# A change to a kernel

A Trainium2 kernel in raw Bass. Each change is traced through the code before it is run; then its result is given, and at the end why.

## The inputs

From the reference program:

~~~python
D_MODEL = 2048
BATCH = 1
SEQ = 256
DEPTH = 2
MEM_LEN = 256
HEAD_DIM = 128
RET_HEADS = 4
RET_WIDTH = RET_HEADS * HEAD_DIM
RET_CHUNK = 128
MLA_HEADS = 4
MLA_NOPE = 128
MLA_ROPE = 64
MLA_V = 128
MLA_Q_RANK = 384
MLA_KV_RANK = 128
MLA_WIDTH = MLA_HEADS * MLA_V
ATTN_BLOCK = 128
MLSTM_HEADS = 4
MLSTM_WIDTH = MLSTM_HEADS * HEAD_DIM
MLSTM_CHUNK = 128
CONV_WIDTH = 4
MEM_HEADS = 4
MEM_WIDTH = MEM_HEADS * HEAD_DIM
MIX_WIDTH = RET_WIDTH + MLA_WIDTH + MLSTM_WIDTH + MEM_WIDTH
ROPE_THETA = 10000.0
LN_EPS = 1e-5
RMS_EPS = 1e-6
DEEPNORM_ALPHA = (2 * DEPTH) ** 0.25
DEEPNORM_BETA = (8 * DEPTH) ** -0.25
IN_SPLITS = (RET_WIDTH, RET_WIDTH, RET_WIDTH,
             MLA_Q_RANK, MLA_KV_RANK, MLA_ROPE,
             MLSTM_WIDTH, MLSTM_WIDTH, MLSTM_WIDTH,
             MLSTM_HEADS, MLSTM_HEADS,
             MEM_WIDTH,
             MIX_WIDTH)
IN_WIDTH = sum(IN_SPLITS)
kernel_name = "hymba_ret_mla_mlstm_deepnorm"
_drawn_inputs = setup_inputs
def setup_inputs(seed: int = 0) -> dict:
    key = jax.random.key(seed)
    ks = jax.random.split(key, 24)
    f32 = jnp.float32
    def nrm(k, shape, std):
        return jax.random.normal(k, shape, f32) * std
    def gain(k, shape):
        return 1.0 + 0.02 * jax.random.normal(k, shape, f32)
    L = DEPTH
    return {
        "x": nrm(ks[0], (BATCH, SEQ, D_MODEL), 1.0),
        "mem": nrm(ks[1], (BATCH, MEM_LEN, D_MODEL), 1.0),
        "positions": jnp.tile(jnp.arange(SEQ, dtype=jnp.int32)[None, :], (BATCH, 1)),
        "w_in": nrm(ks[2], (L, D_MODEL, IN_WIDTH), D_MODEL ** -0.5),
        "ret_norm_g": gain(ks[3], (L, RET_WIDTH)),
        "mla_q_norm_g": gain(ks[4], (L, MLA_Q_RANK)),
        "mla_w_uq": nrm(ks[5], (L, MLA_Q_RANK, MLA_HEADS * (MLA_NOPE + MLA_ROPE)), MLA_Q_RANK ** -0.5),
        "mla_kv_norm_g": gain(ks[6], (L, MLA_KV_RANK)),
        "mla_w_ukv": nrm(ks[7], (L, MLA_KV_RANK, MLA_HEADS * (MLA_NOPE + MLA_V)), MLA_KV_RANK ** -0.5),
        "ml_conv_w": nrm(ks[8], (L, CONV_WIDTH, MLSTM_WIDTH), CONV_WIDTH ** -0.5),
        "ml_conv_b": nrm(ks[9], (L, MLSTM_WIDTH), 0.02),
        "ml_w_q": nrm(ks[10], (L, MLSTM_HEADS, HEAD_DIM, HEAD_DIM), HEAD_DIM ** -0.5),
        "ml_w_k": nrm(ks[11], (L, MLSTM_HEADS, HEAD_DIM, HEAD_DIM), HEAD_DIM ** -0.5),
        "ml_i_bias": nrm(ks[12], (L, MLSTM_HEADS), 0.1),
        "ml_f_bias": jnp.linspace(3.0, 6.0, MLSTM_HEADS, dtype=f32)[None, :] + nrm(ks[13], (L, MLSTM_HEADS), 0.1),
        "ml_skip": gain(ks[14], (L, MLSTM_WIDTH)),
        "ml_norm_g": gain(ks[15], (L, MLSTM_WIDTH)),
        "w_mem_kv": nrm(ks[16], (L, D_MODEL, 2 * MEM_WIDTH), D_MODEL ** -0.5),
        "w_out": nrm(ks[17], (L, MIX_WIDTH, D_MODEL), DEEPNORM_BETA * MIX_WIDTH ** -0.5),
        "ln_g": gain(ks[18], (L, D_MODEL)),
        "ln_b": nrm(ks[19], (L, D_MODEL), 0.02),
    }
def setup_inputs(seed=0):
    import zlib
    import numpy as np
    out = dict(_drawn_inputs(seed))
    spreads = {}
    factors = {'mem': 3.695,
     'ret_norm_g': 8.0,
     'mla_q_norm_g': 8.0,
     'mla_kv_norm_g': 8.0,
     'ml_conv_b': 8.0,
     'ml_i_bias': 64.0,
     'ml_skip': 23.343,
     'ml_norm_g': 8.0,
     'w_mem_kv': 3.553}
    for name, (base, spread) in spreads.items():
        noise = np.random.default_rng([zlib.crc32(name.encode()), seed]).standard_normal(out[name].shape)
        drawn = base * np.exp(spread * noise) if base else spread * noise
        out[name] = __import__('jax').numpy.asarray(drawn.astype(out[name].dtype))
    for name, factor in factors.items():
        out[name] = (out[name] * factor).astype(out[name].dtype)
    return out
~~~

## The kernel

This version passes the check below. Parts that the changes do not touch are left out, as marked.

~~~python
from contextlib import ExitStack
import numpy as np
import concourse.bass as bass
from concourse import mybir
F32 = mybir.dt.float32
F32R = mybir.dt.float32r
I32 = mybir.dt.int32
ALU = mybir.AluOpType
ACT = mybir.ActivationFunctionType
AX = mybir.AxisListType
P = 128
DEPTH = 2
D_MODEL = 2048
SEQ = 256
MEM_LEN = 256
HEADS = 4
HD = 128
NOPE, ROT = 128, 64
QRANK, KVRANK = 384, 128
TAPS = 4
NT = SEQ // P
KT = D_MODEL // P
# ... lines 23 to 140 left out
for _h in range(HEADS):
# ... lines 142 to 145 left out
    _put(DVE_AT, (161, 164, 173, 176)[_h], "mla_max", _h)
    _put(DVE_AT, (165, 168, 177, 180)[_h], "mla_norm", _h)
    _put(DVE_AT, (166, 169, 178, 181)[_h], "turn_head", "mla", _h)
for _s, *_step in [
# ... lines 150 to 160 left out
        (117, "ml_weigh", 0), (118, "ml_weigh", 1), (124, "ml_weigh", 2), (126, "ml_weigh", 3), (126, "skip", 0),
        (127, "ml_out", 0), (128, "ml_out", 1), (132, "ml_out", 2), (134, "ml_out", 3),
# ... lines 163 to 168 stand in the diff
        (194, "mla_out", 0), (204, "mla_out", 1),
        (193, "ret_weigh", 0), (195, "ret_weigh", 1), (203, "ret_weigh", 2), (205, "ret_weigh", 3),
# ... lines 171 to 177 left out
TURN_COLS = {n: 6 * P if n == "rot" or n[:3] == "mla" else 4 * SEQ for n in TURNS}
# ... lines 179 to 222 left out
    def __init__(self, sem, per_layer, before=0, step=1):
        self.sem, self.per_layer, self.before, self.step = sem, per_layer, before, step
    def at(self, layer, i):
        return layer * (self.per_layer * self.step) + (self.before + i + 1) * self.step
def build_trunk(nc, a, out):
    ctx = ExitStack()
    with ctx:
        def sb(name, shape, dt=F32):
            return ctx.enter_context(nc.sbuf_tensor(name, shape, dt))
        def signal(name, per_layer, before=0, step=1):
            return Signal(ctx.enter_context(nc.semaphore(name)), per_layer, before, step)
        mv, rstd = sb("mv", [P, 8, 2]), sb("rstd", [P, 8])
        ln_stats, nmax = sb("ln_stats", [P, NT, NOUT, 6]), sb("nmax", [P, 2, 2])
        with nc.sbuf_tensor("Xr", [P, 4096], F32R) as Xr:
# ... lines 237 to 240 left out
        with nc.sbuf_tensor("gb0", [P, 2 * D_MODEL], F32) as gb0_place:
            pass
        mm = sb("mm", [P, KT, 2, MEM_LEN], F32R)
        mh, ml = mm[:, :, 0, :], mm[:, :, 1, :]
        with nc.sbuf_tensor("Yr", [P, 3328], F32R) as Yr:
            pass
        Y = sb("Y", [P, KT * SEQ])
        raw = sb("raw", [P, RAW, 2 * 512])
        hi, lo = sb("hi", [P, RING, 512], F32R), sb("lo", [P, RING, 512], F32R)
        const = sb("const", [P, NCONST])
        ident_buf = sb("ident", [P, P])
        def both(i, size):
            with nc.sbuf_tensor(f"B{i}r", [P, 4 * SEQ], F32R) as same_place:
                pass
            return sb(f"B{i}", [P, size]), same_place
        row_of = {i: both(i, 4 * SEQ) for i in (1, 2, 4, 5, 6, 7, 8, 9)}
        row_of[0] = both(0, NT * HEADS * (HD + 1))
        cols, stats = sb("cols", [P, NCOLS]), sb("stats", [P, 8, 6])
        row_of[3] = both(3, 4 * (SEQ + PAD))
# ... lines 260 to 268 stand in the diff
            pass
        probT = sb("probT", [P, 2, 512])
        tmp = sb("tmp", [P, 512])
        cos, sin = sb("cos", [P, NT, FR + FM]), sb("sin", [P, 2, NT, FR + FM])
        small = sb("small", [P, NT, SMALL])
        rsum, rinv = sb("rsum", [P, 2, 2]), sb("rinv", [P, 2, 2])
        sumsq, rms = sb("sumsq", [P, 3, NT]), sb("rms", [P, 2, NT])
        den = sb("den", [P, 2, NT])
        ln_mv = sb("ln_mv", [P, NT, 2])
        ln_nmu, ln_rstd, ln_shift = sb("ln_nmu", [P, NT]), sb("ln_rstd", [P, NT]), sb("ln_shift", [P, NT])
        half = sb("half", [P, 8])
        pos = sb("pos", [P, NT], I32)
        warm = sb("warm", [P, 1])
        gb0 = gb0_place[:, :].rearrange("p (a n) -> p a n", a=2)
        xT0 = Y[:, :].rearrange("p (j w) -> p j w", j=8)
        memT = [B[i][:, 0:4 * SEQ] for i in range(4)]
        turn1 = B[4][:, 0:NT * (FR + FM)].rearrange("p (i f) -> p i f", i=NT)
        whole = B[4][:, 512:512 + 2 * NT * (FR + FM)].rearrange("p (a i f) -> p a i f", a=2, i=NT)
        angle = B[5][:, 0:2 * NT * (FR + FM)].rearrange("p (a i f) -> p a i f", a=2, i=NT)
        heads = lambda buf: buf[:, 0:1024].rearrange("p (h t) -> p h t", h=HEADS)
        tokens = lambda buf: buf[:, 0:1024].rearrange("p (i w) -> p i w", i=NT)
        mKT, cQT = (heads(Br[0]), heads(Br[8])), (heads(Br[2]), heads(Br[5]))
        mV = (tokens(Br[1]), tokens(Br[9]))
        lv1 = B[0][:, 0:NT * HEADS * (HD + 1)].rearrange("p (i h e) -> p i h e", i=NT, h=HEADS)
        mlaV, memo, rkT = tokens(B[1]), heads(B[2]), heads(B[3])
        LX = B[3][:, 0:4 * (SEQ + PAD)].rearrange("p (j t) -> p j t", j=4)
        qk = B[3][:, 0:512].rearrange("p (h d) -> p h d", h=HEADS)
        xcT = mls = B[4][:, 0:1024].rearrange("p (h t) -> p h t", h=HEADS)
        lqT = B[5][:, 0:1024].rearrange("p (h t) -> p h t", h=HEADS)
        cell = B[5][:, 0:1024].rearrange("p (i w) -> p i w", i=NT)
        lw = B[6][:, 0:1024].rearrange("p (q h e) -> p q h e", q=2, h=HEADS)
# ... lines 300 to 309 stand in the diff
        wukvp = tuple(b[:, :].rearrange("p (h v e) -> p h v e", h=HEADS, v=2) for b in (Br[1], Yr[:, 0:1024]))
        ckvp = pTl[:, 0, 0:SEQ], pTl[:, 0, SEQ:2 * SEQ]
# ... lines 312 to 315 left out
        yT = Y[:, :].rearrange("p (k t) -> p k t", k=KT)
        junk = tmp
        turn_from = {"c": B[7][:, 0:1024], "cell": B[5][:, 0:1024], "rq": Y[:, 1024:2048], "rk": Y[:, 2048:3072],
                     "ret": Y[:, 0:1024]}
        squares = {"c": B[8][:, 0:1024], "cell": B[6][:, 0:1024], "rq": Y[:, 0:1024], "rk": Y[:, 3072:4096],
                   "ret": B[7][:, 0:1024]}
        turn_to = {"c": B[7][:, 0:1024], "cell": B[5][:, 0:1024], "rq": B[0][:, 0:1024], "rk": B[8][:, 0:1024],
                   "ret": B[8][:, 0:1024]}
        squares["rot"], turn_to["rot"] = B[3][:, 0:6 * P], B[8][:, 0:6 * P]
        rot_blocks = turn_to["rot"].rearrange("p (a n r) -> p n a r", a=4, n=6)
        squares["mla0"], turn_to["mla0"] = Y[:, 1024:1024 + 6 * P], Y[:, 0:6 * P]
        squares["mla1"], turn_to["mla1"] = Y[:, 2048:2048 + 6 * P], B[7][:, 0:6 * P]
        for g in (3, 2):
            squares[f"z{g}"], turn_to[f"z{g}"] = Y[:, g * 1024:(g + 1) * 1024], B[0 if g == 3 else 5][:, 0:1024]
# ... lines 330 to 341 left out
        early = [Br[i][:, :].rearrange("p (a k t) -> p a k t", a=2, k=2) for i in (1, 2, 3, 0)]
        def y_part(part, j):
            if j < len(early):
                return early[j][:, part, :, :]
            return (xh, xl)[part][:, OUT_ORDER[2 * j]:OUT_ORDER[2 * j] + 2, :]
# ... lines 347 to 355 left out
        acc_read = [signal(f"acc_read{p}", 0, before=2) for p in range(2)]
        joined, lo_part = signal("joined", 6), signal("lo_part", 6)
# ... lines 358 to 363 stand in the diff
        x_in = [signal(f"x_in{cb}", 0, step=16) for cb in range(4)]
        kept_in = [signal(f"kept_in{q}", 0, step=16) for q in range(4)]
# ... lines 366 to 391 left out
        qr_done, kr_zero = signal("qr_done", 2), signal("kr_zero", 0)
        cell_var, cell_pow = signal("cell_var", 1), signal("cell_pow", 1)
# ... lines 394 to 400 left out
        roped = signal("roped", 4)
        pt_split = signal("pt_split", 4)
# ... lines 403 to 409 stand in the diff
        finished, gained, diag_done = signal("finished", 0), signal("gained", 0), signal("diag_done", 0)
        scaled, copied = signal("scaled", 0), signal("copied", 0)
# ... lines 412 to 416 left out
        def stand_alone(eng):
            eng.sem_inc(alone.sem, 1)
        def place(l, t, ring):
            return ring[:, (l * SLOTS + t) % RING, 0:width(l, PLACE[t][0])]
        def kept_raw(n):
            return B[4 + n // 2][:, n % 2 * 512:(n % 2 + 1) * 512].rearrange("p (k w) -> p k w", k=2)
        def kept(part, j):
            return (ml, mh)[part][:, 2 * j:2 * j + 2, :]
# ... lines 425 to 429 left out
        def bank(l, job):
            return work[:, bank_of(l, job)[0], :]
        def wait_job(eng, l, *jobs):
            eng.wait_ge(job_done.sem, job_done.at(0, max(JOB[(l, *job)] for job in jobs)))
        def wait_read(eng, l, *jobs):
            last = {}
            for job in jobs:
                b, u = bank_of(l, job)
                last[b] = max(u, last.get(b, 0))
            for b, u in last.items():
                eng.wait_ge(bank_read[b].sem, bank_read[b].at(0, u))
        def free_bank(l, *job):
            return bank_read[bank_of(l, job)[0]].sem
# ... lines 443 to 459 left out
        def sums(name, q):
            if name == "lx":
                return LX[:, 2 * q:2 * q + 2, PAD:PAD + SEQ]
            if name[0] == "z":
                return yT[:, 4 * int(name[1]) + 2 * q:4 * int(name[1]) + 2 * q + 2, :]
            return heads(B[5])[:, 2 * q:2 * q + 2, :]
        def uq_high(l):
# ... lines 467 to 472 stand in the diff
            if name == "wukv":
                return (wukv[:, 2 * i:2 * i + 2], wukvp[0][:, 2 * i:2 * i + 2], wukvp[1][:, 2 * i:2 * i + 2],
# ... lines 475 to 481 left out
            if name in ("memk", "cq"):
                h, rest = {"memk": mKT, "cq": cQT}[name]
                if name == "memk":
                    return turned_tokens(name, i), by_square(h, i), by_square(rest, i), kq_split.sem
                return sums(name, i), h[:, 2 * i:2 * i + 2, :], rest[:, 2 * i:2 * i + 2, :], kq_split.sem
            if name == "mem_pT":
                h, rest = (x[:, i % 2, :].rearrange("p (n a r) -> p n a r", n=4, a=4) for x in (pTh, pTl))
                return turned_head("mem", i), h, rest, pt_split.sem
# ... lines 490 to 503 left out
        def _(sp):
            for l in range(DEPTH):
                for m in range(PAIRS):
# ... lines 507 to 526 left out
                        sp.dma_start(freq[:, :], a["freq"]).then_inc(rotary_in.sem, 16)
                    if l == 0 and m == 14:
                        sp.dma_start(ident, a["ident"]).then_inc(ident_in.sem, 16)
# ... lines 530 to 536 stand in the diff
                          .then_inc(lw_in.sem, 16)
                    if m == 22:
# ... lines 539 to 562 left out
                    if m in TURN_IN_AT:
# ... lines 564 to 567 left out
                        if name == "mla1":
                            wait_job(sp, l, ("mla_scores", HEADS - 1))
                        if name == "mem0":
                            wait_job(sp, l, ("mem_scores", HEADS - 1))
                        if name == "rot":
                            wait_job(sp, l, ("mla_qn", 1))
# ... lines 574 to 589 left out
            for b, (i, n) in enumerate(FINAL):
# ... lines 591 to 596 left out
                elif i == 0:
                    sp.wait_ge(finished.sem, 1)
                elif b < 2 + BY_MATMUL:
# ... lines 600 to 606 left out
        def _(pool):
            pool.wait_ge(ready.sem, 1)
            def root(dst, src, n):
                return pool.tensor_tensor(dst, src, half[:, 0:n], ALU.pow)
            for l in range(DEPTH):
                for r in range(2):
                    pool.wait_ge(var_done.sem, var_done.at(l, r))
# ... lines 614 to 619 stand in the diff
                if l == DEPTH - 1:
                    for i in range(NT):
# ... lines 622 to 630 left out
        def _(act):
# ... lines 632 to 634 left out
            act.activation(warm[:, :], half[:, 0:1], ACT.Copy)
# ... lines 636 to 640 left out
            def m_hi(n):
                k, part = mem_part(n)
                q = max(q for q, (first, _) in enumerate(MEM_PIECES) if first <= k.start)
                act.wait_ge(memb_in[q].sem, 16)
                act.activation(mh[:, k, :], part, ACT.Copy).then_inc(mem_hi.sem, 1)
            m_hi(0)
            for l in range(DEPTH):
# ... lines 648 to 659 left out
                def x_hi_(j):
                    if l == 0:
                        act.wait_ge(xT_in[j // 2].sem, 16)
                        act.activation(xh[:, 2 * j:2 * j + 2, :], xT0[:, j, :].rearrange("p (k t) -> p k t", k=2),
                                       ACT.Copy).then_inc(x_hi.sem, 1)
# ... lines 665 to 671 left out
                def y_hi_(j):
# ... lines 673 to 686 left out
                    act.activation(y_part(0, j), yT[:, k:k + 2, :], ACT.Copy).then_inc(y_hi.sem, 1)
                def kept_hi_(n):
# ... lines 689 to 692 left out
                    act.activation(kept(0, KEPT_PAIRS[n]), kept_raw(n), ACT.Copy).then_inc(kept_hi.sem, 1)
                def hi_of(name):
                    def go(i):
# ... lines 696 to 710 left out
                        src, part, _, _ = operand(l, name, i)
                        act.activation(part, src, ACT.Copy).then_inc(hi_part.sem, 1)
# ... lines 713 to 720 left out
                def mem_exp(h):
# ... lines 722 to 728 left out
                    e.then_inc(free_bank(l, "mem_scores", h), 1)
# ... lines 730 to 740 left out
                def akv(i):
                    wait_chunk(act, l, CI["akv"])
                    if i:
                        act.activation(small[:, i, :], A(l, "akv", i)[:, KVRANK:AKV_W], ACT.Copy)
                        act.activation(junk[:, 0:KVRANK], A(l, "akv", i)[:, 0:KVRANK], ACT.Square,
                                       accum_out=sumsq[:, 0, i:i + 1]).then_inc(sq_done.sem, 1)
                    else:
                        act.activation(small[:, i, :], A(l, "akv", i)[:, KVRANK:AKV_W], ACT.Copy)
# ... lines 749 to 760 left out
                def pair(name, dst):
                    def evacuate(i):
                        wait_job(act, l, (name, i))
# ... lines 764 to 769 stand in the diff
                    act.activation(qk[:, :, :], bank(l, ("ml_fold", 0)).rearrange("p (h d) -> p h d", h=HEADS), ACT.Copy)\
                       .then_inc(free_bank(l, "ml_fold", 0), 1)
                def softplus(_):
# ... lines 773 to 781 left out
                def lv(i):
                    wait_chunk(act, l, CI["lv"])
                    act.wait_ge(ones_done.sem, ones_done.at(l, 0))
                    act.activation(lv1[:, i, :, 0:HD], A(l, "lv", i).rearrange("p (h e) -> p h e", h=HEADS), ACT.Copy)\
# ... lines 786 to 789 left out
                def rv_(i):
# ... lines 791 to 793 left out
                    act.activation(rv[:, i, :], A(l, "rv", i), ACT.Copy).then_inc(acc_sem(l, "rv"), 1)
                def kpeT(_):
                    wait_turned(act, l, "rot")
                    for r in range(2):
# ... lines 798 to 811 stand in the diff
                                   turn_to["rk"].rearrange("p (a i j r) -> p i j a r", a=4, i=NT, j=4)[:, i],
                                   ACT.Copy).then_inc(keys_turned.sem, 1)
# ... lines 814 to 826 left out
                steps = {"m_hi": m_hi, "normalise": normalise, "rotary": rotary, "x_hi": x_hi_, "y_hi": y_hi_, "memk": hi_of("memk"), "wukv": hi_of("wukv"), "ckvT": hi_of("ckvT"), "wuq": hi_of("wuq"), "cqT": hi_of("cqT"),
                         "cq": hi_of("cq"), "part": part_, "mem_exp": mem_exp, "mem_pT": hi_of("mem_pT"),
# ... lines 829 to 835 stand in the diff
                    if l == 0 and t == 0:
                        act.wait_ge(raw_head.sem, 16)
                        act.activation(hi[:, 0, 0:w // 2], raw[:, 0, 0:w // 2], ACT.Copy).then_inc(head_hi.sem, 1)
                        act.activation(hi[:, 0, w // 2:w], raw[:, 0, w // 2:w], ACT.Copy).then_inc(hi_done.sem, 1)
# ... lines 840 to 845 left out
                    act.activation(place(l, t, hi), raw[:, s, (t % 2) * w:(t % 2 + 1) * w], ACT.Copy)\
# ... lines 847 to 851 left out
            act.activation(tmp[:, P:2 * P], ident, ACT.Copy, scale=ln_rstd[:, 0:1]).then_inc(diag_done.sem, 1)
            act.wait_ge(scaled.sem, 1)
            act.activation(X[:, 0, FIRST_BY_MATMUL:D_MODEL], work[:, NBANK - 1, 0:D_MODEL - FIRST_BY_MATMUL], ACT.Copy).then_inc(copied.sem, 1)
            act.wait_ge(ln_pow.sem, ln_pow.at(l, 1))
            act.activation(tmp[:, 0:P], ident, ACT.Copy, scale=ln_rstd[:, 1:2]).then_inc(diag_done.sem, 1)
            for b in range(BY_MATMUL):
                act.wait_ge(scaled.sem, b + 2)
                act.activation(X[:, 1, b * 512:(b + 1) * 512], A_out3(b), ACT.Copy).then_inc(copied.sem, 1)
# ... lines 860 to 862 left out
        def _(pe):
            pe.sem_inc(tile_used.sem, RING)
# ... lines 865 to 867 left out
            for l in range(DEPTH):
# ... lines 869 to 875 left out
                def product(o, a_, b_, start=True, stop=True):
                    (ah, al), (bh, bl) = a_, b_
                    pe.matmul(o, ah, bh, start=start, stop=False)
                    pe.matmul(o, al, bh, start=False, stop=False)
                    return pe.matmul(o, ah, bl, start=False, stop=stop)
                def both(parts, at):
                    return tuple(at(x) for x in parts)
# ... lines 883 to 961 left out
                def mla_qr(i):
# ... lines 963 to 965 left out
                    for k in range(3):
                        m = product(o[:, 0:HEADS * ROT].rearrange("p (h e) -> p h e", h=HEADS),
                                    both((ch, cl), lambda x: x[:, k, i * P:(i + 1) * P]),
                                    both((wh, wl), lambda x: x[:, k, :, NOPE:]), start=k == 0, stop=k == 2)
                    m.then_inc(job_done.sem, 1)
                def mla_kn(q):
                    pe.wait_ge(kv_split.sem, kv_split.at(l, 2))
                    o = take("mla_kn", q)
                    for h in (2 * q, 2 * q + 1):
                        m = product(o[:, (h % 2) * 256:(h % 2 + 1) * 256], both(wukvp, lambda x: x[:, h, 0, :]), ckvp)
                    m.then_inc(job_done.sem, 1)
                def mla_qn(q):
                    (wh, ch), (wl, cl) = uq_high(l), uq_low
                    o = take("mla_qn", q)
                    for h in (2 * q, 2 * q + 1):
                        for k in range(3):
                            m = product(o[:, (h % 2) * 256:(h % 2 + 1) * 256], both((wh, wl), lambda x: x[:, k, h, 0:NOPE]),
                                        both((ch, cl), lambda x: x[:, k, :]), start=k == 0, stop=k == 2)
                    m.then_inc(job_done.sem, 1)
                def mla_v(i):
                    o = take("mla_v", i)
                    product(o.rearrange("p (h e) -> p h e", h=HEADS), both(ckvp, lambda x: x[:, i * P:(i + 1) * P]),
# ... lines 988 to 1002 stand in the diff
                    wait_turned(pe, l, f"mla{q}")
                    stand_alone(pe)
                    o = take("mla_out", q)
# ... lines 1006 to 1012 left out
                def ret_scores(h):
                    if h == 0:
                        wait_turned(pe, l, "rq")
                        pe.wait_ge(keys_turned.sem, keys_turned.at(l, 1))
                        stand_alone(pe)
# ... lines 1018 to 1038 left out
                for t in range(SLOTS):
# ... lines 1040 to 1053 left out
                    if l == 0 and t == 0:
                        for h in range(2):
                            part = slice(h * w // 2, (h + 1) * w // 2)
# ... lines 1057 to 1117 left out
            pe.wait_ge(kept_lo.sem, KT // 2)
            for i in range(NT):
                o, q = acc[:, p, i, 0:w], slice(i * P, (i + 1) * P)
                for k in range(KT):
# ... lines 1122 to 1125 left out
                    m = pe.matmul(o, ah, wl, start=False, stop=k == KT - 1)
                m.then_inc(first_rows.sem if i == 0 else tile_used.sem, 1 if i == 0 else KT)
# ... lines 1128 to 1140 left out
                  .then_inc(scaled.sem, 1)
        @block.vector
        def _(dve):
            dve.memset(tmp[:, 0:P], 1.0).then_inc(filled.sem, 1)
            dve.memset(half[:, :], -0.5).then_inc(ready.sem, 1)
            dve.memset(krT[ROT:P, 0, :], 0.0)
            dve.memset(krT[0:ROT, 1, :], 0.0).then_inc(kr_zero.sem, 1)
            for p in range(2):
                dve.sem_inc(acc_read[p].sem, 2)
            for b in range(NBANK):
                dve.sem_inc(bank_read[b].sem, 1)
            dve.sem_inc(lo_done.sem, 2 * RAW)
# ... lines 1153 to 1157 left out
            def take_lo(l, t):
# ... lines 1159 to 1163 left out
                dve.tensor_tensor(place(l, t, lo), raw[:, s, (t % 2) * w:(t % 2 + 1) * w],
                                  place(l, t, hi).bitcast(F32), ALU.subtract).then_inc(lo_done.sem, 1)
            def m_lo(n):
                k, part = mem_part(n)
                dve.wait_ge(mem_hi.sem, n + 1)
                dve.tensor_tensor(ml[:, k, :], part, mh[:, k, :].bitcast(F32), ALU.subtract).then_inc(mem_lo.sem, 1)
# ... lines 1170 to 1182 left out
            for l in range(DEPTH):
# ... lines 1184 to 1202 left out
                def x_lo_(j):
                    dve.wait_ge(x_hi.sem, x_hi.at(l, j))
                    src, part = xT0[:, j, :].rearrange("p (k t) -> p k t", k=2), xh[:, 2 * j:2 * j + 2, :].bitcast(F32)
                    if l:
# ... lines 1207 to 1212 left out
                        m.then_inc(free_bank(l, "xT", j), 1)
                        wait_read(dve, l, ("xT", j))
                        src = tmp[:, :].rearrange("p (k t) -> p k t", k=2)
                    dve.tensor_tensor(xl[:, 2 * j:2 * j + 2, :], src, part, ALU.subtract).then_inc(x_lo.sem, 1)
# ... lines 1217 to 1225 left out
                def offset(b):
# ... lines 1227 to 1229 left out
                    if b == 7:
                        dve.sem_inc(gb0_free.sem, 1)
                def kept_lo_(n):
                    dve.wait_ge(kept_hi.sem, n + 1)
                    j = KEPT_PAIRS[n]
                    dve.tensor_tensor(kept(1, j), kept_raw(n), kept(0, j).bitcast(F32), ALU.subtract).then_inc(kept_lo.sem, 1)
                def y_lo_(j):
# ... lines 1237 to 1248 left out
                    dve.tensor_tensor(y_part(1, j), yT[:, k:k + 2, :], y_part(0, j).bitcast(F32),
                                      ALU.subtract).then_inc(y_lo.sem, 1)
                def memv(i):
                    wait_chunk(dve, l, CI["memv"])
                    src, part, rest, free = operand(l, "memv", i)
                    link(dve.tensor_copy(part, src))
                    dve.tensor_tensor(rest, src, part.bitcast(F32), ALU.subtract).then_inc(free, 1)
                def lo_of(name, i):
                    dve.wait_ge(hi_part.sem, hi_part.at(l, HI_STEPS.index((name, i))))
                    src, part, rest, free = operand(l, name, i)
                    dve.tensor_tensor(rest, src, part.bitcast(F32), ALU.subtract).then_inc(free, 1)
                def turn_head(name, h):
# ... lines 1261 to 1264 left out
                    if name == "mem":
                        src = prob[:, h % 2, :].rearrange("p (i k n) -> p k i n", i=NT, k=2)
                        dst = squares[group].rearrange("p (b g k i r) -> p g k i b r", b=4, g=2, k=2, i=NT)[:, h % 2]
# ... lines 1268 to 1287 left out
                def out_pair(name, dst):
                    def evacuate(q):
                        wait_job(dve, l, (name, q))
                        if name == "mem_out":
                            dve.wait_ge(turn_out["mem1"].sem, turn_out["mem1"].at(l, 0))
                        dve.tensor_copy(dst[:, 2 * q:2 * q + 2, :], bank(l, (name, q)).rearrange("p (j t) -> p j t", j=2))\
                           .then_inc(free_bank(l, name, q), 1)
                    return evacuate
# ... lines 1296 to 1339 left out
                def turn(name):
# ... lines 1341 to 1355 left out
                    if name in READ_FROM_ACC:
                        dve.wait_ge(squared[name].sem, squared[name].at(l, 0))
                        dve.sem_inc(acc_sem(l, name), 2)
# ... lines 1359 to 1372 left out
                def gates(_):
# ... lines 1374 to 1379 left out
                    dve.sem_inc(free_bank(l, "gateT", 0), 1)
                    dve.scalar_tensor_tensor(row[2], row[1], -1.0, row[1], ALU.mult, ALU.max).then_inc(gate_abs.sem, 1)
                def gate_scan(part):
# ... lines 1383 to 1386 left out
                    elif part == 1:
                        link(dve.tensor_tensor(row[0], row[0], row[3], ALU.subtract))
# ... lines 1389 to 1405 left out
                       .then_inc(c_scaled.sem, 1)
                def gate_cols(_):
# ... lines 1408 to 1413 stand in the diff
                    if h == 0:
                        wait_read(dve, l, ("gate_cols", 0))
# ... lines 1416 to 1418 left out
                    dve.scalar_tensor_tensor(gap[:, h % 2, 0:256], o, gcol[:, 0, h:h + 1], big[:, 0:256],
                                             ALU.subtract, ALU.max)
                    dve.scalar_tensor_tensor(gap[:, h % 2, 256:TRI], o[:, P:256], gcol[:, 1, h:h + 1], big[:, 256:TRI],
                                             ALU.subtract, ALU.max).then_inc(gap_done.sem, 1)
                def ml_weigh(h):
                    wait_job(dve, l, ("ml_scores", h), ("ml_out", h - 2) if h >= 2 else ("mem_out", 1))
                    dve.wait_ge(decay_done.sem, decay_done.at(l, h))
                    dve.scalar_tensor_tensor(probT[:, h % 2, 0:TRI], bank(l, ("ml_scores", h))[:, 0:TRI], HEAD_SCALE,
                                             gap[:, h % 2, :], ALU.mult, ALU.mult).then_inc(free_bank(l, "ml_scores", h), 1)
                def ml_out(h):
                    wait_job(dve, l, ("ml_out", h), ("ml_scores", HEADS - 1))
                    o = bank(l, ("ml_out", h))[:, 0:NT * (HD + 1)].rearrange("p (i e) -> p i e", i=NT)
# ... lines 1431 to 1437 left out
                    m.then_inc(free_bank(l, "ml_out", h), 1)
# ... lines 1439 to 1452 left out
                def cell_norm(i):
                    dve.wait_ge(cell_pow.sem, cell_pow.at(l, 0))
# ... lines 1455 to 1475 left out
                def q_rope(i):
                    wait_job(dve, l, ("mla_qr", i))
                    link(rope(qr[:, i, :], bank(l, ("mla_qr", i))[:, 0:HEADS * ROT], cos[:, i, FR:], sin[:, :, i, FR:], FM))
                    dve.sem_inc(free_bank(l, "mla_qr", i), 1)
                    dve.tensor_tensor(qr[:, i, :], qr[:, i, :], tmp[:, 0:HEADS * ROT], ALU.add).then_inc(qr_done.sem, 1)
                    dve.wait_ge(qr_done.sem, qr_done.at(l, i))
                def rope_ret(name, dst, n):
                    def go(i):
                        wait_chunk(dve, l, CI[name])
                        if name == "rq" and i == 0:
                            wait_job(dve, l, ("mla_qn", 1))
                        rope(dst[:, i, :], A(l, name, i), cos[:, i, 0:FR], sin[:, :, i, 0:FR], FR).then_inc(acc_sem(l, name), 1)
                        wait_acc_read(dve, l, CI[name], halves=i + 1)
                        dve.tensor_tensor(dst[:, i, :], dst[:, i, :], tmp[:, :], ALU.add).then_inc(roped.sem, 1)
                        dve.wait_ge(roped.sem, roped.at(l, n + i))
                    return go
                def mla_max(h):
                    wait_job(dve, l, ("mla_scores", h))
                    dve.tensor_tensor(prob[:, h % 2, 0:TRI], bank(l, ("mla_scores", h))[:, 0:TRI], tri, ALU.add)\
                       .then_inc(free_bank(l, "mla_scores", h), 1)
                    wait_read(dve, l, ("mla_scores", h))
# ... lines 1497 to 1500 left out
                def mla_norm(h):
# ... lines 1502 to 1507 left out
                def ret_weigh(h):
                    wait_job(dve, l, ("ret_scores", h), *([("ret_out", 0)] if h >= 2 else []))
                    dve.tensor_tensor(probT[:, h % 2, 0:TRI], bank(l, ("ret_scores", h))[:, 0:TRI], decay[:, h, :],
                                      ALU.mult).then_inc(free_bank(l, "ret_scores", h), 1)
# ... lines 1512 to 1523 left out
                def ret_norm(q):
# ... lines 1525 to 1529 left out
                    m.then_inc(free_bank(l, "ret_out", q), 1)
                    if q:
                        wait_read(dve, l, ("ret_out", q))
                        dve.sem_inc(ret_normed.sem, 1)
# ... lines 1534 to 1537 left out
                def joined_(name, q):
                    p = acc_turn(l, CI[f"{name}{q}"])[1]
                    dve.wait_ge(lo_part.sem, lo_part.at(l, JOINED.index((name, q))))
                    dve.tensor_tensor(sums(name, q), acc[:, p, :, 0:SEQ], sums(name, q), ALU.add).then_inc(joined.sem, 1)
                    wait_joined(dve, l, name, q)
                    dve.sem_inc(acc_read[p].sem, 2)
                def gate(g, i):
# ... lines 1545 to 1548 left out
                    else:
                        wait_read(dve, l, ({3: "mem_out", 1: "mla_out"}[g], 1))
# ... lines 1551 to 1565 left out
                steps = {"angles": angles_, "lo": lo_of, "x_lo": x_lo_, "m_lo": m_lo, "gain": gain, "offset": offset, "kept_lo": kept_lo_, "y_lo": y_lo_, "memv": memv, "mem_max": mem_max, "mem_norm": mem_norm,
                         "mem_out": out_pair("mem_out", memo), "conv": conv, "rms": rms_, "ckv": ckv, "cqn": cqn_,
                         "kpe_rope": kpe_rope, "gates": gates, "gate_scan": gate_scan, "skip": skip, "ones": ones,
# ... lines 1569 to 1575 stand in the diff
                    if l < DEPTH - 1 or t < SLOT_AT[LAST]:
                        take_lo(l, t)
# ... lines 1578 to 1582 left out
                stand_alone(dve)
# ... lines 1584 to 1707 left out
~~~

## The check

Each version is built for the chip and then run in the instruction-level simulator with its race detector on. The run must end, and the outputs must be finite and agree with the reference within bounds. A version can fail by a data race, a semaphore race, a deadlock, NaN or inf, wrong values, a read of memory that it has not written, or a refusal by the build. The simulator fills memory that was never written with NaN and refuses most reads of bytes that still belong to an earlier tile.

## Change 1, to the kernel above

~~~diff
--- before.py
+++ after.py
@@ -163,6 +163,7 @@
         (136, "cell_gate", 0), (137, "cell_gate", 1), (139, "cell_stats", 0), (140, "cell_stats", 1),
         (142, "cell_norm", 0), (144, "cell_norm", 1), (145, "turn", "cell"),
         (137, "q_rope", 0), (138, "q_rope", 1), (139, "turn_rotary", 0),
+        (141, "mla_low", 0), (143, "mla_low", 1), (146, "mla_low", 2), (147, "mla_low", 3), (154, "mla_low", 4), (155, "mla_low", 5),
         (162, "cellT", 0), (168, "cellT", 1),
         (148, "rope_rq", 0), (150, "rope_rq", 1), (152, "turn", "rq"),
         (170, "rope_rk", 0), (171, "rope_rk", 1), (174, "turn", "rk"),
@@ -260,9 +261,9 @@
         gcol, freq = sb("gcol", [P, 4, HEADS]), sb("freq", [P, FR + FM])
         B, Br = zip(*(row_of[i] for i in range(10)))
         qr = sb("qr", [P, NT, HEADS * ROT])
-        qrT = sb("qrT", [P, 2, SEQ])
+        qrT = sb("qrT", [P, 2, SEQ], F32R)
         krr = sb("krr", [P, NT, P])
-        krT = sb("krT", [P, 2, SEQ])
+        krT = sb("krT", [P, 2, SEQ], F32R)
         prob = sb("prob", [P, 2, 512])
         pTl = sb("pTl", [P, 2, 512], F32R)
         with nc.sbuf_tensor("pTh", [P, 2, 512], F32R) as pTh:
@@ -300,10 +301,10 @@
         row = [B[6][0:HEADS, r * SEQ:(r + 1) * SEQ] for r in range(4)]
         sigo = rv = B[6][:, 0:1024].rearrange("p (i w) -> p i w", i=NT)
         cqn = B[7][:, 0:NT * 512].rearrange("p (i w) -> p i w", i=NT)
-        knT = B[7][:, 0:1024].rearrange("p (h t) -> p h t", h=HEADS)
+        knT = heads(Br[7])
         cT = B[8][:, 0:1024].rearrange("p (j t) -> p j t", j=4)
         mrow = B[3][:, 0:1024].rearrange("p (h t) -> p h t", h=HEADS)
-        qnT = mlao = B[9][:, 0:1024].rearrange("p (h t) -> p h t", h=HEADS)
+        qnT, mlao = heads(Br[9]), heads(B[9])
         gb = Y[:, :].rearrange("p (a n) -> p a n", a=2)
         wukv = Y[:, 0:1024].rearrange("p (h v e) -> p h v e", h=HEADS, v=2)
         wuq = Y[:, 1024:1024 + 3 * HEADS * (NOPE + ROT)].rearrange("p (k h e) -> p k h e", k=3, h=HEADS)
@@ -358,6 +359,8 @@
         kq_split = signal("kq_split", 4)
         silu_done = signal("silu_done", 6)
         job_done = signal("job_done", 0)
+        mla_hi, mla_lo = signal("mla_hi", 6), signal("mla_lo", 6)
+        low_zero = signal("low_zero", 1)
         bank_read = [signal(f"bank_read{b}", 0, before=1) for b in range(NBANK)]
         memb_in = [signal(f"mem_in{q}", 0, step=16) for q in range(len(MEM_PIECES))]
         rotary_in, ident_in, const_in = (signal(n, 0, step=16) for n in ("rotary_in", "ident_in", "const_in"))
@@ -403,7 +406,6 @@
         squared = {n: signal(f"squared_{n}", 2 if n in ("mem0", "mem1", "mla0", "mla1") else 1) for n in TURNS}
         turn_out = {n: signal(f"turn_out_{n}", 1, step=16) for n in TURNS}
         turn_in = {n: signal(f"turn_in_{n}", 1, step=64) for n in TURNS}
-        rotary_turned = signal("rotary_turned", 2)
         c_scaled, keys_turned = signal("c_scaled", 2), signal("keys_turned", 2)
         alone = signal("alone", 0)
         first_rows = signal("first_rows", 0)
@@ -467,6 +469,10 @@
             place = Xr[:, :] if l == 0 else mm[:, KT // 2:, :, :].rearrange("p k a t -> p (k a t)")
             return (place[:, 0:2304].rearrange("p (k h e) -> p k h e", k=3, h=HEADS),
                     place[:, 2304:3072].rearrange("p (k t) -> p k t", k=3))
+        def mla_rest(l):
+            place = Xr[:, :] if l == 0 else mm[:, KT // 2:, :, :].rearrange("p k a t -> p (k a t)")
+            return (heads(place[:, 0:1024]), place[:, 3072:4096].rearrange("p (h t) -> p h t", h=HEADS),
+                    *(place[:, at:at + 512].rearrange("p (j t) -> p j t", j=2) for at in (1024, 1536)))
         uq_low = (Yr[:, 1024:3328].rearrange("p (k h e) -> p k h e", k=3, h=HEADS),
                   Br[8][:, 0:768].rearrange("p (k t) -> p k t", k=3))
         def operand(l, name, i):
@@ -530,7 +536,7 @@
                     if l == 0 and m == 16:
                         sp.dma_start(const[:, :], a["const"]).then_inc(const_in.sem, 16)
                     if l == 0 and m in (99, 101, 103, 105):
-                        wait_job(sp, l, ("mla_qn", 1))
+                        wait_job(sp, l, ("mla_scores", HEADS - 1))
                         load_x(sp, (m - 99) // 2)
                     if m == 20:
                         sp.dma_start(B[6][:, 0:1024], a["lw"][l:l + 1, :].rearrange("o (p n) -> p (o n)", p=P))\
@@ -614,6 +620,10 @@
                     root(rms[:, r, :], sumsq[:, r, :], NT).then_inc(rms_done.sem, 1)
                 pool.wait_ge(cell_var.sem, cell_var.at(l, 0))
                 root(rstd[:, :], stats[:, :, 0], 8).then_inc(cell_pow.sem, 1)
+                wait_job(pool, l, ("mla_qn", 1))
+                krl = mla_rest(l)[3]
+                pool.memset(krl[ROT:P, 0, :], 0.0)
+                pool.memset(krl[0:ROT, 1, :], 0.0).then_inc(low_zero.sem, 1)
                 for r in range(2):
                     pool.wait_ge(ret_var.sem, ret_var.at(l, r))
                     root(rstd[:, 0:4], stats[:, 0:4, 0], 4).then_inc(ret_pow.sem, 1)
@@ -764,6 +774,12 @@
                         act.activation(dst[:, 2 * i:2 * i + 2, :], bank(l, (name, i)).rearrange("p (j t) -> p j t", j=2),
                                        ACT.Copy).then_inc(free_bank(l, name, i), 1)
                     return evacuate
+                def pair_hi(name, dst):
+                    def evacuate(i):
+                        wait_job(act, l, (name, i))
+                        act.activation(dst[:, 2 * i:2 * i + 2, :], bank(l, (name, i)).rearrange("p (j t) -> p j t", j=2),
+                                       ACT.Copy).then_inc(mla_hi.sem, 1)
+                    return evacuate
                 def ml_fold(_):
                     wait_job(act, l, ("ml_fold", 0))
                     act.wait_ge(conv_done.sem, conv_done.at(l, 0))
@@ -798,14 +814,14 @@
                         half_ = slice(r * ROT, (r + 1) * ROT)
                         m = act.activation(krT[half_, r, :].rearrange("p (i a r) -> p i a r", i=NT, a=4),
                                            rot_blocks[half_, 4:6], ACT.Copy)
-                    m.then_inc(rotary_turned.sem, 1)
+                    m.then_inc(mla_hi.sem, 1)
                 def mla_v(i):
                     wait_job(act, l, ("mla_v", 1))
                     act.activation(mlaV[:, i, :], bank(l, ("mla_v", i)), ACT.Copy).then_inc(free_bank(l, "mla_v", i), 1)
                 def qrT_(_):
                     wait_turned(act, l, "rot")
                     act.activation(qrT[:, :, :].rearrange("p j (i a r) -> p (j i) a r", i=NT, a=4), rot_blocks[:, 0:4], ACT.Copy)\
-                       .then_inc(rotary_turned.sem, 1)
+                       .then_inc(mla_hi.sem, 1)
                 def rkT_(i):
                     wait_turned(act, l, "rk")
                     act.activation(rkT[:, :, i * P:(i + 1) * P].rearrange("p j (a r) -> p j a r", a=4),
@@ -829,7 +845,7 @@
                          "mla_exp": mla_exp, "silu_conv": silu_conv, "akv": akv, "aq": aq,
                          "ml_q": pair("ml_q", lqT), "ml_fold": ml_fold, "softplus": softplus,
                          "gate_floor": gate_floor, "ml_decay": ml_decay, "lv": lv, "lo": lo_, "rv": rv_,
-                         "kpeT": kpeT, "mla_kn": pair("mla_kn", knT), "mla_qn": pair("mla_qn", qnT),
+                         "kpeT": kpeT, "mla_kn": pair_hi("mla_kn", knT), "mla_qn": pair_hi("mla_qn", qnT),
                          "mla_v": mla_v, "qrT": qrT_, "rkT": rkT_, "silu": silu, "kept_hi": kept_hi_}
                 for t in range(SLOTS):
                     w, s = width(l, PLACE[t][0]), (t // 2) % RAW
@@ -988,15 +1004,17 @@
                             both(wukvp, lambda x: x[:, :, 1, :])).then_inc(job_done.sem, 1)
                 def mla_scores(h):
                     if h == 0:
-                        wait_read(pe, l, ("mla_kn", 0), ("mla_kn", 1), ("mla_qn", 0), ("mla_qn", 1))
-                        pe.wait_ge(rotary_turned.sem, rotary_turned.at(l, 1))
+                        pe.wait_ge(mla_lo.sem, mla_lo.at(l, 5))
                         pe.wait_ge(kr_zero.sem, 1)
-                        stand_alone(pe)
+                        pe.wait_ge(low_zero.sem, low_zero.at(l, 0))
+                    qnl, knl, qrl, krl = mla_rest(l)
                     o = take("mla_scores", h)
                     for i, (c0, c1) in enumerate(((0, P), (P, TRI))):
-                        q = slice(i * P, (i + 1) * P)
-                        pe.matmul(o[:, c0:c1], qnT[:, h, q], knT[:, h, 0:c1 - c0], start=True, stop=False)
-                        m = pe.matmul(o[:, c0:c1], qrT[:, h // 2, q], krT[:, h % 2, 0:c1 - c0], start=False, stop=True)
+                        q, n = slice(i * P, (i + 1) * P), c1 - c0
+                        product(o[:, c0:c1], both((qnT, qnl), lambda x: x[:, h, q]),
+                                both((knT, knl), lambda x: x[:, h, 0:n]), stop=False)
+                        m = product(o[:, c0:c1], both((qrT, qrl), lambda x: x[:, h // 2, q]),
+                                    both((krT, krl), lambda x: x[:, h % 2, 0:n]), start=False)
                     m.then_inc(job_done.sem, 1)
                 def mla_out(q):
                     wait_read(pe, l, ("mla_v", 0), ("mla_v", 1))
@@ -1408,6 +1426,27 @@
                     wait_job(dve, l, ("gate_cols", 0))
                     dve.tensor_copy(gcol[:, :, :], bank(l, ("gate_cols", 0))[:, 0:4 * HEADS].rearrange("p (g h) -> p g h", g=4))\
                        .then_inc(free_bank(l, "gate_cols", 0), 1)
+                def mla_low(n):
+                    dve.wait_ge(mla_hi.sem, mla_hi.at(l, n))
+                    qnl, knl, qrl, krl = mla_rest(l)
+                    if n == 2:
+                        wait_job(dve, l, ("mla_qn", 1))
+                    if n < 4:
+                        name, part, rest = (("mla_kn", knT, knl), ("mla_qn", qnT, qnl))[n // 2]
+                        pair = slice(n % 2 * 2, n % 2 * 2 + 2)
+                        dve.tensor_tensor(rest[:, pair, :], bank(l, (name, n % 2)).rearrange("p (j t) -> p j t", j=2),
+                                          part[:, pair, :].bitcast(F32), ALU.subtract).then_inc(mla_lo.sem, 1)
+                        dve.wait_ge(mla_lo.sem, mla_lo.at(l, n))
+                        dve.sem_inc(free_bank(l, name, n % 2), 1)
+                    elif n == 4:
+                        by = lambda x: x[:, :, :].rearrange("p j (i a r) -> p (j i) a r", i=NT, a=4)
+                        dve.tensor_tensor(by(qrl), rot_blocks[:, 0:4], by(qrT).bitcast(F32), ALU.subtract).then_inc(mla_lo.sem, 1)
+                    else:
+                        for r in range(2):
+                            half_ = slice(r * ROT, (r + 1) * ROT)
+                            by = lambda x: x[half_, r, :].rearrange("p (i a r) -> p i a r", i=NT, a=4)
+                            m = dve.tensor_tensor(by(krl), rot_blocks[half_, 4:6], by(krT).bitcast(F32), ALU.subtract)
+                        m.then_inc(mla_lo.sem, 1)
                 def ml_gap(h):
                     dve.wait_ge(mrow_in.sem, mrow_in.at(l, 0))
                     dve.wait_ge(const_in.sem, 16)
@@ -1569,7 +1608,7 @@
                          "turn": turn, "turn_head": turn_head, "turn_rotary": turn_rotary, "cT": cT_, "gate_cols": gate_cols, "ml_gap": ml_gap, "ml_weigh": ml_weigh, "ml_out": ml_out,
                          "cell_gate": cell_gate, "cell_stats": cell_stats, "cell_norm": cell_norm, "cellT": cellT,
                          "q_rope": q_rope, "rope_rq": rope_ret("rq", rqt, 0), "rope_rk": rope_ret("rk", rkt, 2),
-                         "mla_max": mla_max, "mla_norm": mla_norm, "mla_out": out_pair("mla_out", mlao),
+                         "mla_low": mla_low, "mla_max": mla_max, "mla_norm": mla_norm, "mla_out": out_pair("mla_out", mlao),
                          "ret_weigh": ret_weigh, "ret_stats": ret_stats, "ret_norm": ret_norm,
                          "gate": gate, "ret_gate": ret_gate, "residual": residual, "joined": joined_}
                 for t in range(AHEAD, SLOTS + AHEAD):
~~~

### Trace

1. Diff in order.
   - Schedule: `mla_low` 0..5 at DVE slots 141, 143, 146, 147, 154, 155.
   - `qrT`, `krT` become F32R. `knT`, `qnT` become F32R views of B[7], B[9]; `mlao` stays F32 on B[9].
   - Semaphores `mla_hi`, `mla_lo` (6 per layer) and `low_zero` (1 per layer) are added; `rotary_turned` goes.
   - `mla_rest(l)`: columns 0:1024, 3072:4096, 1024:1536 and 1536:2048 of Xr (layer 0) or of mm's upper half (layer 1).
   - SP: `load_x` waits for the last `mla_scores` job.
   - Pool: waits for `mla_qn` 1, then two memsets of `krl`.
   - ACT: `pair_hi`, `kpeT`, `qrT_` increment `mla_hi`.
   - PE: `mla_scores` uses three-term products and new waits; a `stand_alone` goes.
   - DVE: `mla_low` subtracts, then frees the kn and qn banks.

2. Space and shapes. No allocation is added; F32R has the width of F32. `heads(Br[7])` takes 0:1024 of a `[P, 4 * SEQ]` = 1024 column view. The four rest areas are 1024, 1024, 512 and 512 columns and disjoint; their top is 4096, equal to Xr and to 8 × 2 × 256 of mm's half. `(j t)` with j=2 gives t=256, matching `qrT`. The semaphore total rises by 2; the full count is not printed.

3. Do the rests overwrite live `uq_high`? Its weights are at 0:2304 and cq at 2304:3072. `knl` at 3072:4096 touches neither, so `mla_low` 0 and 1 may run before `mla_qn`. `qnl` is first written at n=2, behind `wait_job(dve, l, ("mla_qn", 1))`. `qrl` is written at n=4, later on DVE. `mla_qr` also reads the weights; `q_rope` 1 at slot 138 waits for that job on the same queue. Pool's `krl` memsets wait for `mla_qn` 1, but a `mla_qr` job is covered only if PE runs it first. The maximum job wait covers everything before it in PE order; that order is left out. `krl` in flat columns 1536:2048 is weight row k=2, both NOPE and ROT parts, so `mla_qr` would matter. DVE `q_rope` at 137 against the first qn subtraction, `mla_low` 2, at 146 fits qr first.

4. What else lives at 3072:4096? In layer 0 it is X's place, filled by `load_x`, now held until `("mla_scores", HEADS - 1)`. In layer 1 it is mm tiles 14 and 15, the memory operand. DVE's `ml_weigh` 0 at 127 waits for `mem_out` 1, which needs the memory keys and values finished. So the layer 1 memory products are over before slot 141.

5. Can the kept weights overwrite a rest in layer 1? `kept` writes pairs of `ml` and `mh`, and `kept_lo` reaches `KT // 2` = 8, so mm's upper half is eventually used. The waits in `kept_hi_` and the schedule are left out. The raw copies sit in B[4]..B[7]; B[7] holds `knT` until the scores, and B[6] holds `rv` for the retention output. The first pieces in B[4] and B[5] are not settled by printed lines. It stays an open risk, without a printed conflict.

6. SP's stronger wait. At m=99 the tiles concerned are about 198 onward, while `mla_max` 3 is DVE slot 176. SP waits for score 3, and score 3 needs only tiles already issued. The `mla1` turn already waits for the same job on SP. No cycle appears.

7. Counting `mla_hi`. Layer 0: `at(0, n)` = n+1; layer 1: 6+n+1. ACT gives 2 for kn, 2 for qn, 1 for `qrT_`, 1 for `kpeT`. `mla_low` 4 needs 5 and reads `qrT`; `mla_low` 5 needs 6 and reads `krT`. Is `kpeT` ever the fifth? Then n=4 would read `qrT` early. The ACT order is among the left-out lines. Both follow the rot turn, whose DMA waits for `mla_qn` 1, so both naturally sit late. Nothing printed reverses them.

8. Banks. ACT reads a bank, increments `mla_hi`; DVE waits for it and reads the same bank, so no two engines collide there. DVE waits for its own `mla_lo.at(l, n)` before `dve.sem_inc(free_bank(...))`, so the release follows the read's completion. PE's reuse waits on `bank_read`. One increment per use remains: `pair_hi` no longer adds one.
   Could a held bank stall PE against DVE? kn 0 is freed at 141, kn 1 at 143, before the wait for qn 1 at 146. Even if qn reuses those banks, they are free by then. `rope_rq` 0 at slot 148 already waited for qn 1, so 146 asks two slots earlier. Whether the PE schedule leaves those two slots is not printed.

9. PE waits. Removed: four `wait_read`s and `rotary_turned`. `mla_lo.at(l, 5)` needs all six DVE subtractions, and DVE had waited for all six ACT writes, so both parts of all four operands are ordered before `mla_scores` 0. `kr_zero` covers the fixed zeros of `krT`; `low_zero.at(l, 0)` covers `krl`. The data halves of `krl` are `[0:64, 0]` and `[64:128, 1]`, the zero halves the opposite ones, so every byte is written. `stand_alone` only raises `alone`; no printed line waits on it.

10. Products. `product(..., stop=False)` starts and leaves open; the second has `start=False` and default stop. Columns 0:128 finish before the group on 128:TRI starts, so the second `first_mm` clears bits of a finished group only. By the Trainium skill's account of PSUM, data stays when bits are cleared. The dropped low×low term is of second order.

11. Lifetime of `rot_blocks` in B[8]. DVE now reads it at 154 and 155. The next named target of B[8] is turn `rk`, prepared by DVE at 174, after these reads on DVE. `mlao` reuses B[9] only after `mla_out`, which follows the scores. B[7] for `mla1` waits for score 3.

12. Operand rules. `mla_low` has at most one PSUM input. For n=5 both SBUF inputs start at partition 0 or both at 64, so VectorE's two-input quadrant hazard from the Trainium skill does not arise. F32R inputs are bitcast to F32; F32R outputs of subtract and ACT Copy already occur in `take_lo` and `hi`. New is a memset onto an F32R destination, on DVE (`krT`) and Pool (`krl`). The Trainium skill does not say whether a memset may carry that dtype; the builder's view is a remaining risk.

13. Pool's new wait sits after `cell_pow` and before `ret_pow`. `mla_qn` 1 is reached before the retention output, which alone needs `ret_pow`. No cycle.

14. Weighing. No certain fault is found. The riskiest new access is `qnl` over the high weights, closed by the `("mla_qn", 1)` wait; the scores' reads are closed by `mla_lo.at(l, 5)`. Left open are the F32R memset at the build, the left-out ACT order and the `kept_hi_` waits. The forecast is a pass, with a build refusal or a race as the main alternatives.

Verdict before the run: it passes the check (chance of passing: 66 in 100).

### Result

The version was refused by the build.

~~~text
AssertionError: memset: ap has dtype dt.float32r, which MEMSET cannot write (the compiler back end fails NEFF generation with NCC_IXCG864, an ISA check); memset a float32 bitcast of the access pattern instead, ap.bitcast(dt.float32), which fills it with the constant's float32 bits (a float32r matmul truncates the low 12 mantissa bits of whatever the tile holds)
  line 1744, in kernel: build_trunk(nc, args, out)
  line 612, in build_trunk: @block.gpsimd
  line 625, in _: pool.memset(krl[ROT:P, 0, :], 0.0)
~~~

## Trying a fix

Steps 12 and 14 named this risk: `pool.memset(krl[ROT:P, 0, :], 0.0)` at line 625 takes a `dt.float32r` view, which MEMSET cannot write. The second `krl` memset and both `krT` memsets, retyped by this change, share the fault. Each needs a float32 bitcast of its destination.

~~~diff
--- before.py
+++ after.py
@@ -623,6 +623,6 @@
                 wait_job(pool, l, ("mla_qn", 1))
                 krl = mla_rest(l)[3]
-                pool.memset(krl[ROT:P, 0, :], 0.0)
-                pool.memset(krl[0:ROT, 1, :], 0.0).then_inc(low_zero.sem, 1)
+                pool.memset(krl[ROT:P, 0, :].bitcast(F32), 0.0)
+                pool.memset(krl[0:ROT, 1, :].bitcast(F32), 0.0).then_inc(low_zero.sem, 1)
                 for r in range(2):
                     pool.wait_ge(ret_var.sem, ret_var.at(l, r))
@@ -1162,6 +1162,6 @@
             dve.memset(tmp[:, 0:P], 1.0).then_inc(filled.sem, 1)
             dve.memset(half[:, :], -0.5).then_inc(ready.sem, 1)
-            dve.memset(krT[ROT:P, 0, :], 0.0)
-            dve.memset(krT[0:ROT, 1, :], 0.0).then_inc(kr_zero.sem, 1)
+            dve.memset(krT[ROT:P, 0, :].bitcast(F32), 0.0)
+            dve.memset(krT[0:ROT, 1, :].bitcast(F32), 0.0).then_inc(kr_zero.sem, 1)
             for p in range(2):
                 dve.sem_inc(acc_read[p].sem, 2)
~~~

All four memsets then write float32 views of the same bytes, and zero is unchanged by the truncation of the low 12 bits. Shapes, space, semaphore counts and order stay as they were. The refusal came before any run, so a hidden race remains possible: the left-out order of `kpeT` and `qrT_` on ACT, the waits of `kept_hi_`, or a late `mla_qr` read beside the Pool memsets. A pass is more likely than not. Chance of passing: 72 in 100.

The patched version failed with a data race.

~~~text
RaceCondition: Serialization hazard (Pool instruction with Q7 core 4 writing SBUF partitions 64-79 then Pool instruction with Q7 core 0 writing SBUF partitions 64-79): the earlier instruction is Pool instruction #8 and engine Pool is only synchronized with Pool instructions through #7 when the current instruction issues; two Q7 cores both reading, or both writing, the same 16 SBUF partitions at the same time can corrupt data and hang the Pool engine (seen on trn2 hardware). Make the Pool engine wait for the earlier instruction's completion before it issues the current one.
Earlier instruction:
I-918 :  PL TensorTensor wait:S[cell_var]>=1 out=[dt.float32@rstd_set:[[8, 128], [1, 8]]] in=[dt.float32@stats_set:[[48, 128], [6, 8]], dt.float32@half_set:[[8, 128], [1, 8]]] op=AluOpType.pow  update:S[cell_pow]++1
Current instruction:
[cut]
~~~

### A second try, on top of the first

The first fault is gone: the build accepts the bitcasts, and a Pool hazard that the refusal hid now shows. Pool instruction #8, the `cell_pow` pow on `rstd`, starts at partition 0, so core 4 writes partitions 64-79. The current instruction is cut, but the change's first `krl` memset starts at `ROT` = 64, where core 0 takes 64-79. The wait for `mla_qn` 1 does not prove #8 complete. The next `ret_pow` root, again from partition 0, meets the same mismatch after that memset. A repair can be matching cores or completion waits on both sides. One memset of all of `krl` from partition 0 gives each core its own partitions on both sides; DVE must then wait for `low_zero` before writing the data halves.

~~~diff
--- before.py
+++ after.py
@@ -623,6 +623,5 @@
                 wait_job(pool, l, ("mla_qn", 1))
                 krl = mla_rest(l)[3]
-                pool.memset(krl[ROT:P, 0, :].bitcast(F32), 0.0)
-                pool.memset(krl[0:ROT, 1, :].bitcast(F32), 0.0).then_inc(low_zero.sem, 1)
+                pool.memset(krl[:, :, :].bitcast(F32), 0.0).then_inc(low_zero.sem, 1)
                 for r in range(2):
                     pool.wait_ge(ret_var.sem, ret_var.at(l, r))
@@ -1443,4 +1442,5 @@
                         dve.tensor_tensor(by(qrl), rot_blocks[:, 0:4], by(qrT).bitcast(F32), ALU.subtract).then_inc(mla_lo.sem, 1)
                     else:
+                        dve.wait_ge(low_zero.sem, low_zero.at(l, 0))
                         for r in range(2):
                             half_ = slice(r * ROT, (r + 1) * ROT)
~~~

Every partition is now written by the same core in the pow, the memset and the next pow. `low_zero` still rises once per layer. The new DVE wait needs only `cell_pow` and `mla_qn` 1, both ahead of `mla_low` 5, so no cycle appears. The data halves are overwritten after the zeros. Races behind this one, over the left-out ACT order, `mla_qr` or `kept_hi_`, are still possible, yet a pass is more likely. Chance of passing: 70 in 100.

The patched version passed the check.

The run confirms that the bitcasts clear the build and the single `krl` memset clears the Pool race; the patched version was not run on a chip. The patch cures both. It gives up the overlap of `mla_low` 5 with the zero fill, a wait that no run tested alone. "needs only `cell_pow` and `mla_qn` 1" is false: no printed Pool line waits for `cell_pow`; Pool waits for `cell_var`, among others. "completion waits on both sides" asks for too much: the core mismatch at the `ret_pow` root is real, but that root first waits for `ret_var`. `ret_weigh` 0 stands at DVE slot 193, behind `mla_max` 0 at 161, whose scores waited for `low_zero`. So the memsets are complete by then if `ret_var` is raised after `ret_weigh`; the line that raises it is left out.

## Why change 1 failed

MEMSET cannot write float32r; that rule comes from the build's message. Before the change `krT` was F32, which kept the untouched DVE memsets legal, and there was no `krl` memset.

The second fault has its own rule. The Q7 cores of a Pool compute instruction are counted from the operand's start partition, and by the Trainium skill's GPSIMD page consecutive Pool instructions are no barrier between cores. Before the change, the printed Pool instructions with `rstd` and `rms` all started at partition 0, so each core met only its own partitions.

On a chip. The build refuses this version, so no program exists and nothing reaches a chip.

The trace in hindsight. Step 12 set the memset apart from the Copy and subtract that already write F32R, but step 14 left it as an open risk for the build. All four memsets and their dtypes were printed; the MEMSET rule itself came only with the message.

Step 13 looked at Pool for a cycle only. The start partitions were printed too: `rstd[:, :]` begins at 0 and `krl[ROT:P, 0, :]` at 64. Counting cores from those starts would have shown the hazard at the first memset, which no printed wait orders after the completion of the `cell_pow` root. The first try's forecast listed the left-out ACT order, `kept_hi_` and `mla_qr` as possible races, and missed this one in the lines that it patched.

Step 4 misreads a slot: the schedule puts `ml_weigh` 0 at 117, and 127 is the slot of `ml_out` 0. The conclusion stands, since 117 is also before slot 141.

Step 3 is too narrow where it says that a `mla_qr` job is covered only if PE runs it first. Pool's wait for `cell_var` also covers it if `cell_stats`, at DVE slots 139 and 140, raises that semaphore, because `q_rope` 1 at 138 waits for the job on the same queue. The line that raises `cell_var` is left out.

To carry over. When a change turns a buffer to float32r, or adds a memset on a view of such a buffer, check every memset on it, unchanged lines included: MEMSET cannot write a float32r destination, whatever Copy and subtract may write; a float32 bitcast of the destination passes.
